# Down projection: weight combinations of the summed blocks moved from the Vector engine to GpSimd

A Trainium2 kernel in raw Bass, reviewed for correctness before it was run.

## The reference

~~~python
import jax, jax.numpy as jnp
from jax import lax
import numpy as np
D_MODEL = 2048
BATCH = 1
SEQ = 256
DEPTH = 1
HEAD_DIM = 128
MIX_WIDTH = D_MODEL
N_HEADS = MIX_WIDTH // HEAD_DIM
N_HEADS_MOBA = N_HEADS // 2
N_HEADS_DIL = N_HEADS - N_HEADS_MOBA
W_MOBA = N_HEADS_MOBA * HEAD_DIM
W_DIL = N_HEADS_DIL * HEAD_DIM
QKV_SPLITS = (W_MOBA, 2 * W_MOBA, 3 * W_MOBA, 3 * W_MOBA + W_DIL, 3 * W_MOBA + 2 * W_DIL)
ROT_DIM = HEAD_DIM // 4
ROPE_THETA = 500000.0
MOBA_BLOCK = 256
MOBA_TOPK = 3
MOBA_QCHUNK = 32
DIL_PAIRS = ((128, 1), (512, 4), (2048, 16))
DIL_BLOCK = 128
D_FF = 4 * D_MODEL
CONV_WIDTH = 3
RMS_EPS = 1e-6
SCALE = HEAD_DIM ** -0.5
NEG = -1e30
kernel_name = 'hymba_moba_dilated_convffn_block'
def rms_norm(x, g):
    xf = x.astype(jnp.float32)
    y = xf * lax.rsqrt(jnp.mean(xf * xf, axis=-1, keepdims=True) + RMS_EPS)
    return (y * g.astype(jnp.float32)).astype(x.dtype)
def partial_rope(t, positions):
    half = ROT_DIM // 2
    inv_freq = ROPE_THETA ** (-jnp.arange(half, dtype=jnp.float32) / half)
    ang = positions.astype(jnp.float32)[..., None] * inv_freq
    cos = jnp.cos(ang)[:, :, None, :]
    sin = jnp.sin(ang)[:, :, None, :]
    tr = t[..., :ROT_DIM].astype(jnp.float32)
    t1, t2 = tr[..., :half], tr[..., half:]
    rot = jnp.concatenate([t1 * cos - t2 * sin, t2 * cos + t1 * sin], axis=-1).astype(t.dtype)
    return jnp.concatenate([rot, t[..., ROT_DIM:]], axis=-1)
def moba_attention(q, k, v):
    B, S, H, Dh = q.shape
    nb = -(-S // MOBA_BLOCK)
    Sp = nb * MOBA_BLOCK
    k_top = min(MOBA_TOPK, nb - 1)
    pad = ((0, 0), (0, Sp - S), (0, 0), (0, 0))
    kbh = jnp.pad(k, pad).reshape(B, nb, MOBA_BLOCK, H, Dh).transpose(0, 3, 1, 2, 4)
    vbh = jnp.pad(v, pad).reshape(B, nb, MOBA_BLOCK, H, Dh).transpose(0, 3, 1, 2, 4)
    q_pos = jnp.arange(S, dtype=jnp.int32)
    q_blk = q_pos // MOBA_BLOCK
    qh = q.transpose(0, 2, 1, 3)
    own = jnp.broadcast_to(q_blk[None, None, :, None], (B, H, S, 1))
    own_valid = jnp.ones((B, H, S, 1), dtype=bool)
    if k_top > 0:
        k_mean = jnp.mean(kbh.astype(jnp.float32), axis=3)
        gate = jnp.einsum('bhsd,bhnd->bhsn', qh.astype(jnp.float32), k_mean)
        fully_past = jnp.arange(nb)[None, :] < q_blk[:, None]
        gate = jnp.where(fully_past, gate, NEG)
        _, top_idx = lax.top_k(gate, k_top)
        top_idx = top_idx.astype(jnp.int32)
        sel = jnp.concatenate([top_idx, own], axis=-1)
        valid = jnp.concatenate([top_idx < q_blk[:, None], own_valid], axis=-1)
    else:
        sel, valid = own, own_valid
    nsel = sel.shape[-1]
    C = MOBA_QCHUNK
    NC = S // C
    def to_chunks(t):
        return jnp.moveaxis(t.reshape((B, H, NC, C) + t.shape[3:]), 2, 0)
    bi = jnp.arange(B)[:, None, None, None]
    hi = jnp.arange(H)[None, :, None, None]
    def chunk(args):
        qc, selc, validc, posc = args
        kg = kbh[bi, hi, selc]
        vg = vbh[bi, hi, selc]
        s = jnp.einsum('bhcd,bhcjkd->bhcjk', qc, kg, preferred_element_type=jnp.float32) * SCALE
        key_pos = selc[..., None] * MOBA_BLOCK + jnp.arange(MOBA_BLOCK, dtype=jnp.int32)
        mask = validc[..., None] & (key_pos <= posc[None, None, :, None, None])
        s = jnp.where(mask, s, NEG).reshape(B, H, C, nsel * MOBA_BLOCK)
        p = jax.nn.softmax(s, axis=-1).reshape(B, H, C, nsel, MOBA_BLOCK)
        return jnp.einsum('bhcjk,bhcjkd->bhcd', p.astype(vg.dtype), vg,
                          preferred_element_type=jnp.float32)
    out = lax.map(chunk, (to_chunks(qh), to_chunks(sel), to_chunks(valid), q_pos.reshape(NC, C)))
    return jnp.moveaxis(out, 0, 2).reshape(B, H, S, Dh).transpose(0, 2, 1, 3)
def dilated_branch(q, k, v, window, dilation):
    B, S, H, Dh = q.shape
    n_back = window // dilation
    unit = dilation * DIL_BLOCK
    Sp = -(-S // unit) * unit
    L = Sp // dilation
    nblk = L // DIL_BLOCK
    def split(t):
        t = jnp.pad(t, ((0, 0), (0, Sp - S), (0, 0), (0, 0))).reshape(B, L, dilation, H, Dh)
        return t.transpose(0, 2, 3, 1, 4).reshape(B, dilation, H, nblk, DIL_BLOCK, Dh)
    def with_prev(t):
        prev = jnp.pad(t, ((0, 0), (0, 0), (0, 0), (1, 0), (0, 0), (0, 0)))[:, :, :, :-1]
        return jnp.concatenate([prev, t], axis=4)
    qs = split(q)
    kk = with_prev(split(k))
    vv = with_prev(split(v))
    s = jnp.einsum('brhnqd,brhnkd->brhnqk', qs, kk, preferred_element_type=jnp.float32) * SCALE
    qi = jnp.arange(DIL_BLOCK) + DIL_BLOCK
    ki = jnp.arange(2 * DIL_BLOCK)
    dist = qi[:, None] - ki[None, :]
    band = (dist >= 0) & (dist <= n_back)
    blk_ok = (jnp.arange(nblk)[:, None, None] > 0) | (ki[None, None, :] >= DIL_BLOCK)
    mask = band[None] & blk_ok
    s = jnp.where(mask, s, NEG)
    m = jnp.max(s, axis=-1, keepdims=True)
    p = jnp.exp(s - m)
    den = jnp.sum(p, axis=-1, keepdims=True)
    o = jnp.einsum('brhnqk,brhnkd->brhnqd', p.astype(vv.dtype), vv,
                   preferred_element_type=jnp.float32) / den
    lse = (m + jnp.log(den))[..., 0]
    o = o.reshape(B, dilation, H, L, Dh).transpose(0, 3, 1, 2, 4).reshape(B, Sp, H, Dh)[:, :S]
    lse = lse.reshape(B, dilation, H, L).transpose(0, 3, 1, 2).reshape(B, Sp, H)[:, :S]
    return o, lse
def dilated_mixture(q, k, v):
    outs, lses = [], []
    for window, dilation in DIL_PAIRS:
        o, lse = dilated_branch(q, k, v, window, dilation)
        outs.append(o)
        lses.append(lse)
    w = jax.nn.softmax(jnp.stack(lses, axis=0), axis=0)
    return jnp.sum(w[..., None] * jnp.stack(outs, axis=0), axis=0)
def conv_glu_ffn(h, w_gate, w_up, conv_w, conv_b, w_down):
    S = h.shape[1]
    g = h @ w_gate
    u = h @ w_up
    gp = jnp.pad(g, ((0, 0), (CONV_WIDTH - 1, 0), (0, 0)))
    g = conv_b + gp[:, 0:S] * conv_w[0]
    for j in range(1, CONV_WIDTH):
        g = g + gp[:, j:j + S] * conv_w[j]
    return (jax.nn.gelu(g, approximate=True) * u) @ w_down
def setup_inputs(seed: int = 0) -> dict:
    key = jax.random.key(seed)
    ks = jax.random.split(key, 14)
    f32 = jnp.float32
    def nrm(k, shape, scale):
        return jax.random.normal(k, shape, f32) * scale
    def gain(k, n):
        return 1.0 + 0.02 * jax.random.normal(k, (DEPTH, n), f32)
    return {
        'x': jax.random.normal(ks[0], (BATCH, SEQ, D_MODEL), f32),
        'positions': jnp.broadcast_to(jnp.arange(SEQ, dtype=jnp.int32), (BATCH, SEQ)),
        'attn_pre_g': gain(ks[1], D_MODEL),
        'w_qkv': nrm(ks[2], (DEPTH, D_MODEL, 3 * MIX_WIDTH), D_MODEL ** -0.5),
        'moba_out_g': gain(ks[3], W_MOBA),
        'dil_out_g': gain(ks[4], W_DIL),
        'w_o': nrm(ks[5], (DEPTH, MIX_WIDTH, D_MODEL), MIX_WIDTH ** -0.5),
        'attn_post_g': gain(ks[6], D_MODEL),
        'ffn_pre_g': gain(ks[7], D_MODEL),
        'w_gate': nrm(ks[8], (DEPTH, D_MODEL, D_FF), D_MODEL ** -0.5),
        'w_up': nrm(ks[9], (DEPTH, D_MODEL, D_FF), D_MODEL ** -0.5),
        'conv_w': nrm(ks[10], (DEPTH, CONV_WIDTH, D_FF), CONV_WIDTH ** -0.5),
        'conv_b': nrm(ks[11], (DEPTH, D_FF), 0.01),
        'w_down': nrm(ks[12], (DEPTH, D_FF, D_MODEL), D_FF ** -0.5),
        'ffn_post_g': gain(ks[13], D_MODEL),
    }
def reference(x, positions, attn_pre_g, w_qkv, moba_out_g, dil_out_g, w_o, attn_post_g,
              ffn_pre_g, w_gate, w_up, conv_w, conv_b, w_down, ffn_post_g):
    B, S, _ = x.shape
    for l in range(DEPTH):
        h = rms_norm(x, attn_pre_g[l])
        qkv = h @ w_qkv[l]
        qa, ka, va, qb, kb, vb = jnp.split(qkv, QKV_SPLITS, axis=-1)
        qa = partial_rope(qa.reshape(B, S, N_HEADS_MOBA, HEAD_DIM), positions)
        ka = partial_rope(ka.reshape(B, S, N_HEADS_MOBA, HEAD_DIM), positions)
        va = va.reshape(B, S, N_HEADS_MOBA, HEAD_DIM)
        qb = partial_rope(qb.reshape(B, S, N_HEADS_DIL, HEAD_DIM), positions)
        kb = partial_rope(kb.reshape(B, S, N_HEADS_DIL, HEAD_DIM), positions)
        vb = vb.reshape(B, S, N_HEADS_DIL, HEAD_DIM)
        oa = moba_attention(qa, ka, va).astype(x.dtype).reshape(B, S, W_MOBA)
        ob = dilated_mixture(qb, kb, vb).astype(x.dtype).reshape(B, S, W_DIL)
        mix = jnp.concatenate([rms_norm(oa, moba_out_g[l]), rms_norm(ob, dil_out_g[l])], axis=-1)
        x = x + rms_norm(mix @ w_o[l], attn_post_g[l])
        h = rms_norm(x, ffn_pre_g[l])
        y = conv_glu_ffn(h, w_gate[l], w_up[l], conv_w[l], conv_b[l], w_down[l])
        x = x + rms_norm(y, ffn_post_g[l])
    return x
_drawn_inputs = setup_inputs
def setup_inputs(seed=0):
    import zlib
    import numpy as np
    out = dict(_drawn_inputs(seed))
    spreads = {}
    factors = {'moba_out_g': 17.632,
     'dil_out_g': 16.813,
     'attn_post_g': 3.406,
     'ffn_pre_g': 3.417,
     'conv_b': 24.02,
     'ffn_post_g': 16.659}
    for name, (base, spread) in spreads.items():
        noise = np.random.default_rng([zlib.crc32(name.encode()), seed]).standard_normal(out[name].shape)
        drawn = base * np.exp(spread * noise) if base else spread * noise
        out[name] = __import__('jax').numpy.asarray(drawn.astype(out[name].dtype))
    for name, factor in factors.items():
        out[name] = (out[name] * factor).astype(out[name].dtype)
    return out
~~~

## The kernel before

This version passed the check below.

Parts that the change does not touch are left out, as marked.

~~~python
from contextlib import ExitStack
import concourse.bass as bass
from concourse import mybir
ALU = mybir.AluOpType
ACT = mybir.ActivationFunctionType
AX_X = mybir.AxisListType.X
F32 = mybir.dt.float32
F32R = mybir.dt.float32r
I32 = mybir.dt.int32
P = 128
SEQ = 256
D = 2048
DFF = 4 * D
DH = 128
HEADS = D // DH
GROUP_HEADS = HEADS // 2
GROUP_W = GROUP_HEADS * DH
TT = SEQ // P
KT = D // P
FT = DFF // P
CHUNK = 512
CT = CHUNK // P
QUADS = HEADS // CT
CHUNKS_PER_GROUP = GROUP_W // CHUNK
UNIT = 1024
RING = 4
CHUNK_UNITS = KT // 2
QUAD_UNITS = 3 * CHUNK_UNITS
OUT_CHUNKS = D // CHUNK
O_START = QUADS * QUAD_UNITS
O_UNITS = OUT_CHUNKS * CHUNK_UNITS
F_START = O_START + O_UNITS
F_ITERS = DFF // CHUNK
F_UNITS = 2 * CHUNK_UNITS
D_START = F_START + F_ITERS * F_UNITS
PASSES = 2
PAIRS = FT // 2
SUMMED = ((5, 9, 13, 17, 21, 25, 29), (4, 8, 12, 16, 20, 24, 27))
SLOTS = 6
A_SLOTS = 8
KEYS = 3 * P
SCALE = float(DH) ** -0.5
EPS = 1e-6
ROT = DH // 4
NEG = -1e30
TWO_PI_PARTS = (6.28125, 2029 / 2.0 ** 20, 3.019915981956753e-07)
ROUND_MAGIC = 12582912.0
PI = 3.1415925
# ... lines 49 to 68 left out
def layer_kernel(nc, x, positions, attn_pre_g, w_qkv, moba_dil_g, w_o, attn_post_g, ffn_pre_g,
                 w_gate, w_up, conv, w_down, ffn_post_g, identity, score_mask, key_count,
                 rope_cols, out):
    with ExitStack() as ctx:
        def sb(name, shape, dt=F32):
            return ctx.enter_context(nc.sbuf_tensor(name, shape, dt))
        def sem(name):
            return ctx.enter_context(nc.semaphore(name))
# ... lines 77 to 110 left out
        KIB = 1024
        ARENA = 80 * KIB
# ... lines 113 to 131 left out
        V = place("V", [P, TT, CHUNK])
# ... lines 133 to 174 left out
        X_PARTS = ((0, 256), (256, 512), (512, 1024), (1024, 1536), (1536, 2048))
        OPENING, WARM_UP = 3, 8
        table_warm = sb("table_warm", [P, 1])
        psum = ctx.enter_context(nc.psum_tensor("psum", [P, 8 * CHUNK], F32))
        bank = [psum[:, b * CHUNK:(b + 1) * CHUNK] for b in range(8)]
        Q_BANK, V_BANK, WARM_BANK, S_BANK, O_BANK = 0, 2, 5, 6, 7
        PAIR = 2 * P
        PAIR_UNITS = CHUNK_UNITS // 2
        PAIR_PHASES = ((0, 0), (1, 0), (0, 1), (1, 1))
        PAIR_BANKS = ((0, 1), (2, 3), (4, 5), (0, 1))
        FIRST_K_BANKS = ((4, 5), (6, 7))
        QK_ROW_BANK = (0, 4)
        HEAD_ORDER = tuple((part, 2 * pair + h) for pair in range(2) for part in range(2) for h in range(2))
        HEAD_PLACE = {head: place for place, head in enumerate(HEAD_ORDER)}
        FIRST_HEAD_AT = (12, 13, 16, 17, 18, 19, 20, 21)
        HEAD_AT = (10, 11, 14, 15, 18, 19, 20, 21)
        GATE_BANK, UP_BANK, ENTRY_BANKS = 0, 2, (2, 3, 6, 7)
        QUADRANT = 32
        SSQ_COL = KEYS
# ... lines 194 to 283 left out
        HALF = CHUNK_UNITS // 2
# ... lines 285 to 287 left out
        ATTEND_AT = (0, 4, 8, 12)
        ATTEND_TAIL = (-4, -1, 1, 3)
        GROUP_AT = 9
        LAST_CHUNK_AT = (OUT_CHUNKS - 1) * HALF
        GROUP_B_AT = OUT_CHUNKS * HALF
# ... lines 293 to 312 left out
        FRONT = 4
        T_BLOCKS = (P // QUADRANT) ** 2
# ... lines 315 to 317 left out
        WIDE_FROM = SUMMED[0][0]
        slot_of, slot_free, first_slot, last_slot, entry, entry_block = [], [], [], [], [], []
        in_turn = [(s, D_START - RING + s + 1) for s in range(RING)]
        for g, (p, q) in enumerate(blocks):
# ... lines 322 to 325 left out
            for v in range(first_slot[g], first_slot[g] + (4 if summed else 2)):
                s, free = in_turn.pop(0)
                slot_of.append(s)
                slot_free.append(free)
                in_turn.append((s, D_START + v + 1))
            last_slot.append(len(slot_of) - 1)
            entry.append(len(entry_block))
            entry_block += [g, g] if summed else [g]
        ENDS = tuple(PAIRS * p + SUMMED[p][-1] for p in range(PASSES))
        FINAL = PASSES * PAIRS - 2
        def slot_used(v):
            return D_START + v + 1
        def block_used(g):
            return slot_used(last_slot[g])
        def unit_taken(u):
            return D_START + u + 1 if u < 0 else D_START + first_slot[u // 2] + u % 2 + 1
        def sums_before(g):
            return sum(q in SUMMED[p] for p, q in blocks[:g])
        def c_bank(p, t, c):
            return bank[4 * (1 - p) + 2 * t + c]
# ... lines 346 to 356 left out
        def _(sp):
            def load(rnd, s, src, parts):
                wait_from(sp, s_lo, 4 * rnd + s - 3)
                dst = stage[s][:, :].rearrange("p (a n) -> p a n", a=parts)
                sp.dma_start(dst, src).then_inc(s_stage[s], 16)
            def load_x(q):
                cs = slice(*X_PARTS[q])
                sp.dma_start(resid[:, :, cs], x_rows[:, :, cs]).then_inc(s_x[q], 16)
            def load_half(n, kk):
                sp.dma_start(stage[n][:, kk * CHUNK:(kk + 1) * CHUNK],
                             qkv_rows[:, 2 * n + kk, 0:CHUNK]).then_inc((s_open_w[n], s_stage[n])[kk], 16)
            def load_quad(i):
                def at(part):
# ... lines 370 to 403 left out
            with sp.Fori(1, QUADS - 1) as i:
                load_quad(i)
            sp.dma_start(post_g[:, :], attn_post_g.to_broadcast((P, D))).then_inc(s_post_g, 16)
            load_quad(QUADS - 1)
            for m, (c, kp) in enumerate(o_units):
                load((O_START + m) // RING, m % RING,
                     o_rows[:, 2 * kp:2 * kp + 2, c * CHUNK:(c + 1) * CHUNK], 2)
# ... lines 411 to 416 left out
            load_ffn(0)
            sp.dma_start(ffn_g[:, :], ffn_post_g.to_broadcast((P, D))).then_inc(s_ffn_g, 16)
            with sp.Fori(1, F_ITERS) as i:
                load_ffn(i)
            for g, (p, q) in enumerate(blocks):
                for j in range(2):
                    u = 2 * g + j
                    sp.wait_ge(s_lo, unit_taken(u - RING))
                    sp.dma_start(stage[u % RING][:, :], down_rows[:, 2 * q + j, p * UNIT:(p + 1) * UNIT]
                                 ).then_inc(s_stage[u % RING], 16)
            for t in range(TT):
                for c in (0, 2):
# ... lines 429 to 433 left out
        def _(act):
            act.dma_start(cols[:, 0:KT], attn_pre_g).then_inc(s_cols, 16)
            act.dma_start(pos_i[:, :], positions.to_broadcast((ROT, SEQ))).then_inc(s_rope_in, 16)
            act.dma_start(rope_c[:, :], rope_cols).then_inc(s_rope_in, 16)
            act.wait_ge(s_ones, 1)
            nc.scalar.activation(table_warm[:, :], ones[:, 0:1], ACT.Copy)
            def high_part(rnd, s):
                act.wait_ge(s_stage[s], 16 * (rnd + 1))
                wait_from(act, s_used, 4 * rnd + s - 3)
                nc.scalar.copy(w_hi[s][:, :], stage[s][:, :]).then_inc(s_hi, 1)
# ... lines 444 to 446 left out
            def opening_high_right(n):
                act.wait_ge(s_stage[n], 16)
                nc.scalar.copy(w_hi[n][:, CHUNK:UNIT], stage[n][:, CHUNK:UNIT]).then_inc(s_hi, 1)
            def opening_row_high(k):
                act.wait_ge(s_open_xT, k + 1)
# ... lines 452 to 471 left out
            def attend(i, n, at):
                for h in range(CT):
                    g = i * CT + (h - CT)
                    if n == at[h] + 5:
                        act.wait_ge(s_max, g + 1)
                        for t, (a, b) in enumerate(((0, P), (P, KEYS))):
                            nc.scalar.activation(exps[:, a:b], masked[:, a:b], ACT.Exp, scale=SCALE,
                                                 bias=neg_max[:, t:t + 1]).then_inc(s_exp, 1)
# ... lines 480 to 632 left out
            ffn(1)
            with act.Fori(2, F_ITERS) as i:
                ffn(i)
            def gated_high(g):
                p, q = blocks[g]
                e = entry[g]
                act.wait_ge(s_used, D_START - CHUNK_UNITS + e + 1 if e < A_SLOTS
                            else block_used(entry_block[e - A_SLOTS]))
                if p == 0:
                    act.wait_ge(s_a_out, q // 2 + 1)
                nc.scalar.copy(a_hi(e), aT[:, 2 * q:2 * q + 2, :]).then_inc(s_a_hi, 1)
            def gated_sum_high(g):
                e = entry[g] + 1
                act.wait_ge(s_used, D_START - CHUNK_UNITS + e + 1 if e < A_SLOTS
                            else block_used(entry_block[e - A_SLOTS]))
                act.wait_ge(s_a_sum, 4 * sums_before(g) + 4)
                nc.scalar.copy(a_hi(e), a_sum).then_inc(s_a_hi, 1)
            def slot_high(v, src, width=UNIT):
                if slot_free[v]:
                    act.wait_ge(s_used, slot_free[v])
                else:
                    act.wait_ge(s_a_out, F_ITERS)
                nc.scalar.copy(w_hi[slot_of[v]][:, 0:width], src).then_inc(s_hi, 1)
            def unit_high(g, j, width=UNIT):
                u = 2 * g + j
                act.wait_ge(s_stage[u % RING], 16 * ((D_START + u) // RING + 1))
                slot_high(first_slot[g] + j, stage[u % RING][:, 0:width], width)
            def sum_high(g, n):
                act.wait_ge(s_w_sum, 3 * sums_before(g) + (1, 3)[n])
                slot_high(first_slot[g] + 2 + n, w_sum[n])
            def squares(n, src):
                p, t, c = n // 4, n // 2 % 2, n % 2
# ... lines 665 to 667 left out
            def take_first_product(p):
                act.wait_ge(s_used, block_used(ENDS[p]))
                nc.scalar.copy(y_of(p, 0, 0), p_bank(p, 0)[:, :]).then_inc(s_p1, 1)
            for g, (p, q) in enumerate(blocks):
                gated_high(g)
                if q in SUMMED[p]:
                    unit_high(g, 0, CHUNK)
                    unit_high(g, 1)
# ... lines 676 to 678 left out
                else:
                    for j in range(2):
                        if 2 * g + j == 3:
                            up_rows_out(F_ITERS - 1)
                        if 2 * g + j == 6:
                            ffn_gelu(F_ITERS - 1)
                        unit_high(g, j)
                if g in (ENDS[0] + 3, ENDS[1] + 3):
# ... lines 687 to 697 left out
            for t in range(TT):
                for c in (1, 3):
                    act.wait_ge(s_res, t * OUT_CHUNKS + c + 1)
                    act.dma_start(out_rows[:, t, c * CHUNK:(c + 1) * CHUNK],
                                  y_of(c // 2, t, c % 2)).then_inc(s_store, 16)
        @block.gpsimd
        def _(pool):
            chain = Chain(pool, s_pool)
            nc.gpsimd.memset(ones[:, :], 1.0).then_inc(s_ones, 1)
            nc.gpsimd.memset(minus_half[:, :], -0.5).then_inc(s_half, 1)
            nc.gpsimd.memset(wait_carrier[:, :], 0.0).then_inc(s_qk_T, 1)
            nc.gpsimd.memset(sq_sum[0][:, :], 0.0).then_inc(s_sq_sum, 1)
            nc.gpsimd.memset(sq_sum[1][:, :], 0.0).then_inc(s_sq_sum, 1)
            pool.wait_ge(s_sq_sum, 2)
            pool.wait_ge(s_half, 1)
            def inverse_root(k, dst=rms_row):
                pool.wait_ge(s_var, k + 1)
                nc.gpsimd.tensor_tensor(dst[:, :], var[:, :], minus_half[:, :], ALU.pow).then_inc(s_rms, 1)
            inverse_root(0)
            pool.wait_ge(s_table, 1)
            def rotate(idx, t, h):
                sh = shuffled[h % 2]
                pool.wait_ge(s_shuf, idx + 1)
                chain.link(nc.gpsimd.tensor_tensor(t[0:ROT, h, :], t[0:ROT, h, :], rope_cos[:, :], ALU.mult))
                chain.link(nc.gpsimd.tensor_tensor(sh[:, :], sh[:, :], rope_sin[:, :], ALU.mult))
                chain.settle()
                nc.gpsimd.tensor_tensor(t[0:ROT, h, :], t[0:ROT, h, :], sh[:, :], ALU.add).then_inc(s_rope, 1)
            def add_squares(i, h, group):
                g = i * CT + (h - CT)
                pool.wait_ge(s_o_out, 2 * g + 2)
                pool.wait_ge(s_sq_sum, g + 2)
                nc.gpsimd.tensor_tensor(sq_sum[group][:, :], sq_sum[group][:, :], o_sq[h % 2][:, :],
                                        ALU.add).then_inc(s_sq_sum, 1)
            def rotate_quad(i, group):
                for place, (part, h) in enumerate(HEAD_ORDER):
                    if group is not None and place in (0, 3, 4, 6):
                        add_squares(i, (0, 3, 4, 6).index(place), group)
                    rotate(column_quads(i) * (2 * CT) + place, (qT, kT)[part], h)
            def rotate_rows(i, part):
                pool.wait_ge(s_qk_row, (i - 1) * (2 * TT) + (part + 1) * TT)
                rot = qk_rows[part].rearrange("p t (h d) -> p (t h) d", h=CT)
                sines = sin_rows.rearrange("p t h d -> p (t h) d")
                half = ROT // 2
                chain.link(nc.gpsimd.tensor_tensor(rope_part[:, :, 0:half], rot[:, :, half:ROT],
                                                   sines[:, :, 0:half], ALU.mult))
                chain.link(nc.gpsimd.tensor_tensor(rope_part[:, :, half:ROT], rot[:, :, 0:half],
                                                   sines[:, :, half:ROT], ALU.mult))
                chain.settle()
                chain.link(nc.gpsimd.tensor_tensor(rot[:, :, 0:ROT], rot[:, :, 0:ROT],
                                                   cos_rows.rearrange("p t h d -> p (t h) d"), ALU.mult))
                chain.settle()
                nc.gpsimd.tensor_tensor(rot[:, :, 0:ROT], rot[:, :, 0:ROT], rope_part[:, :, :],
                                        ALU.add).then_inc(s_rope_row, 1)
            def rotate_row_quad(i):
                add_squares(i, 0, 0)
                rotate_rows(i, 0)
                add_squares(i, 1, 0)
                add_squares(i, 2, 0)
                rotate_rows(i, 1)
                add_squares(i, 3, 0)
            rotate_quad(0, None)
            pool.wait_ge(s_row_table, 2)
            with pool.Fori(1, QUADS - 1) as i:
                chain.enter(i, 1, 6)
                rotate_row_quad(i)
            chain.leave(QUADS - 2)
            inverse_root(1, group_row)
            rotate_quad(QUADS - 1, 1)
            for h in range(CT):
                add_squares(QUADS, h, 1)
            inverse_root(2, group_row)
            def inverse_root_of(t, k):
                pool.wait_ge(s_var, k + 1)
                nc.gpsimd.tensor_tensor(rms_row[:, t:t + 1], var[:, t:t + 1], minus_half[:, t:t + 1],
                                        ALU.pow).then_inc(s_rms, 1)
            inverse_root_of(0, 3)
            inverse_root_of(1, 4)
            inverse_root(5)
            inverse_root_of(0, 6)
            inverse_root_of(1, 7)
        @block.vector
        def _(dve):
            chain = Chain(dve, s_dve)
            def low_part(rnd, s):
                dve.wait_ge(s_hi, 4 * rnd + s + 1)
                wait_from(dve, s_used, 4 * rnd + s - 3)
                nc.vector.tensor_tensor(w_lo[s][:, :], stage[s][:, :], w_hi[s][:, :].bitcast(F32),
                                        ALU.subtract).then_inc(s_lo, 1)
            def opening_low_left(n):
                dve.wait_ge(s_open_hi, n + 1)
                nc.vector.tensor_tensor(w_lo[n][:, 0:CHUNK], stage[n][:, 0:CHUNK],
                                        w_hi[n][:, 0:CHUNK].bitcast(F32), ALU.subtract).then_inc(s_open_lo, 1)
            def opening_low_right(n):
                dve.wait_ge(s_hi, n + 1)
                nc.vector.tensor_tensor(w_lo[n][:, CHUNK:UNIT], stage[n][:, CHUNK:UNIT],
                                        w_hi[n][:, CHUNK:UNIT].bitcast(F32), ALU.subtract).then_inc(s_lo, 1)
            def opening_row_low(k):
                kk = k % 2
                dve.wait_ge(s_hT_hi, k + 1)
                nc.vector.scalar_tensor_tensor(
                    out=hT_lo[:, k, :], in0=opening_bank(k // 2, kk)[:, kk * SEQ:(kk + 1) * SEQ],
                    scalar=cols[:, k:k + 1], in1=hT_hi[:, k, :].bitcast(F32),
                    op0=ALU.mult, op1=ALU.subtract).then_inc(s_hT_lo, 1)
            def residual_low(b, done, gain):
                for kk in range(2):
                    k = 2 * b + kk
                    dve.wait_ge(s_hT_hi, done + (k if b == 0 else 2 * b + 1) + 1)
                    nc.vector.scalar_tensor_tensor(
                        out=hT_lo[:, k, :], in0=rows_bank(b, kk)[:, kk * SEQ:(kk + 1) * SEQ],
                        scalar=cols[:, gain + k:gain + k + 1], in1=hT_hi[:, k, :].bitcast(F32),
                        op0=ALU.mult, op1=ALU.subtract).then_inc(s_hT_lo, 1)
            def front_row_low(t, k):
                dve.wait_ge(s_front_hi, t * FRONT + (k if k < 2 or t == 1 else FRONT - 1) + 1)
                cs, ts = slice(k % 2 * SEQ + t * P, k % 2 * SEQ + (t + 1) * P), slice(t * P, (t + 1) * P)
                nc.vector.scalar_tensor_tensor(
                    out=hT_lo[:, k, ts], in0=front_bank(t, k)[:, cs],
                    scalar=cols[:, KT + k:KT + k + 1], in1=hT_hi[:, k, ts].bitcast(F32),
                    op0=ALU.mult, op1=ALU.subtract).then_inc(s_front_lo, 1)
            def add_up(parts, t0=0, t1=TT):
                chain.link(nc.vector.tensor_reduce(sumsq[:, t0:t1], parts[:, t0:t1, :], AX_X, ALU.add))
                chain.settle()
            def mean_square_of(t):
                nc.vector.tensor_scalar(var[:, t:t + 1], sumsq[:, t:t + 1], 1.0 / D, EPS,
                                        ALU.mult, ALU.add).then_inc(s_var, 1)
# ... lines 822 to 834 left out
            def angles():
# ... lines 836 to 842 left out
                chain.settle()
                chain.link(nc.vector.tensor_scalar(turns[:, :], turns[:, :], ROUND_MAGIC, None, ALU.subtract))
                chain.settle()
            def reduced_angles():
# ... lines 847 to 862 left out
            def attend(i, n, at, group):
                for h in range(CT):
                    g = i * CT + (h - CT)
                    if n == at[h] + 4:
# ... lines 867 to 869 left out
                        chain.settle()
                        for t, (a, b) in enumerate(((0, P), (P, KEYS))):
                            chain.link(nc.vector.tensor_reduce(row_max[:, t:t + 1], masked[:, a:b], AX_X,
                                                               ALU.max))
# ... lines 874 to 876 left out
                    if n == at[h] + 5:
                        dve.wait_ge(s_exp, 2 * g + 2)
                        if isinstance(i, int) and i == QUADS:
                            dve.wait_ge(s_pT, g)
                        for t, (a, b) in enumerate(((0, P), (P, KEYS))):
                            chain.link(nc.vector.tensor_tensor_reduce(
                                probs[:, a:b], exps[:, a:b],
# ... lines 884 to 887 left out
                        chain.settle()
                        for t, (a, b) in enumerate(((0, P), (P, KEYS))):
                            nc.vector.tensor_scalar(probs[:, a:b], probs[:, a:b], rden[:, t:t + 1], None,
                                                    ALU.mult).then_inc(s_prob, 1)
# ... lines 892 to 948 left out
            def mix_low(half):
                dve.wait_ge(s_mix_hi, half + 1)
                sl = slice(half * CT, (half + 1) * CT)
                nc.vector.tensor_tensor(mixT_lo[:, sl, :], oT[:, sl, :], mixT_hi[:, sl, :].bitcast(F32),
                                        ALU.subtract).then_inc(s_mix_lo, 1)
            ROW_STEPS = {18: (0, 0, 5), 19: (0, 5, 5), 20: (0, 10, 6), 21: (1, 0, 5), 22: (1, 5, 5), 23: (1, 10, 6)}
            def quad(i):
# ... lines 956 to 1084 left out
            def conv_tap_2(i):
                dve.wait_ge(s_gate_T, (i + 1) * T_BLOCKS)
                wait_from(dve, s_a_out, i)
                for j in range(CT):
                    nc.vector.tensor_scalar(act_g[:, j, :], gate_T[:, j, :], tap(2, j, i), tap(3, j, i),
# ... lines 1090 to 1102 left out
            def gated_rows(i):
                dve.wait_ge(s_up_T, (i + 1) * T_BLOCKS)
                dve.wait_ge(s_gelu, i + 1)
                nc.vector.tensor_tensor(aT[:, bass.ds(i * CT, CT), :], up_T[:, :, :], act_g[:, :, :],
                                        ALU.mult).then_inc(s_a_out, 1)
            for n in range(F_UNITS):
                if n < KT // 2:
# ... lines 1110 to 1129 left out
                        add_y(2, 1)
                    if n == 4:
                        add_y(3, 1)
                if n > KT // 2 + 1:
                    low_part((F_START + n) // RING, n % RING)
                if n >= 12:
                    gate_blocks(0, 3 * (n - 12), 3)
            UP_STEPS = {4: (0, 3), 5: (3, 3), 6: (6, 3), 7: (9, 3), 8: (12, 2), 9: (14, 2)}
            UP_STEPS_AT_END = {4: (0, 4), 5: (4, 4), 6: (8, 4), 7: (12, 4)}
            def gating(i, n, up_steps):
                if n == 0:
                    gate_blocks(i, 12, 4)
                if 1 <= n <= 3:
                    (conv_tap_2, conv_tap_1, conv_tap_0)[n - 1](i)
                if n in up_steps:
                    up_blocks(i, *up_steps[n])
                if n == 10:
                    gated_rows(i)
            def ffn(i):
                for n in range(F_UNITS):
                    low_part(i * (F_UNITS // RING) + F_START // RING + n // RING, n % RING)
                    gating(i - 1, n, UP_STEPS)
                    if n >= 12:
                        gate_blocks(i, 3 * (n - 12), 3)
            ffn(1)
            with dve.Fori(2, F_ITERS) as i:
                ffn(i)
            def gated_low(g):
                e, q = entry[g], blocks[g][1]
                dve.wait_ge(s_a_hi, e + 1)
                nc.vector.tensor_tensor(a_lo(e), aT[:, 2 * q:2 * q + 2, :], a_hi(e).bitcast(F32),
                                        ALU.subtract).then_inc(s_a_lo, 1)
            def gated_sum_low(g):
                e = entry[g] + 1
                dve.wait_ge(s_a_hi, e + 1)
                nc.vector.tensor_tensor(a_lo(e), a_sum, a_hi(e).bitcast(F32),
                                        ALU.subtract).then_inc(s_a_lo, 1)
            def slot_low(v, src, width=UNIT):
                dve.wait_ge(s_hi, slot_used(v))
                nc.vector.tensor_tensor(w_lo[slot_of[v]][:, 0:width], src,
                                        w_hi[slot_of[v]][:, 0:width].bitcast(F32), ALU.subtract).then_inc(s_lo, 1)
            def unit_low(g, j, width=UNIT):
                slot_low(first_slot[g] + j, stage[(2 * g + j) % RING][:, 0:width], width)
            def sums(g):
                q, k = blocks[g][1], sums_before(g)
                u = 2 * g
                a11, a21 = aT[:, 2 * q, 0:P], aT[:, 2 * q, P:SEQ]
                a12, a22 = aT[:, 2 * q + 1, 0:P], aT[:, 2 * q + 1, P:SEQ]
                s1, s2 = a_sum[:, 0, 0:P], a_sum[:, 0, P:SEQ]
                s3, s4 = a_sum[:, 1, 0:P], a_sum[:, 1, P:SEQ]
                b = stage_all[:, u % RING * UNIT:(u % RING + 2) * UNIT].rearrange("p (b n) -> p b n", b=4)
                t13 = w_sum[0].rearrange("p (b n) -> p b n", b=2)
                t1 = w_sum[0][:, 0:CHUNK]
                t2, t4 = w_sum[1][:, 0:CHUNK], w_sum[1][:, CHUNK:UNIT]
                before = [h for h, (r, m) in enumerate(blocks[:g]) if m in SUMMED[r]]
                if before:
                    dve.wait_ge(s_lo, block_used(before[-1]))
                    dve.wait_ge(s_a_lo, entry[before[-1]] + 2)
                else:
                    dve.wait_ge(s_a_out, F_ITERS)
                nc.vector.tensor_tensor(s1, a21, a22, ALU.add).then_inc(s_a_sum, 1)
                for j in range(2):
                    dve.wait_ge(s_stage[(u + j) % RING], 16 * ((D_START + u) // RING + 1))
                nc.vector.tensor_tensor(t13, b[:, 1:2, :].to_broadcast([P, 2, CHUNK]), b[:, 0:4:3, :],
                                        ALU.subtract).then_inc(s_w_sum, 1)
                dve.wait_ge(s_a_sum, 4 * k + 1)
                nc.vector.tensor_tensor(s2, s1, a11, ALU.subtract).then_inc(s_a_sum, 1)
                dve.wait_ge(s_w_sum, 3 * k + 1)
                nc.vector.tensor_tensor(t2, b[:, 3, :], t1, ALU.subtract).then_inc(s_w_sum, 1)
                nc.vector.tensor_tensor(s3, a21, a11, ALU.subtract).then_inc(s_a_sum, 1)
                dve.wait_ge(s_w_sum, 3 * k + 2)
                nc.vector.tensor_tensor(t4, b[:, 2, :], t2, ALU.subtract).then_inc(s_w_sum, 1)
                dve.wait_ge(s_a_sum, 4 * k + 2)
                nc.vector.tensor_tensor(s4, a12, s2, ALU.subtract).then_inc(s_a_sum, 1)
            def joint_products(p):
                dve.wait_ge(s_p1, p + 1)
                u1, u2, u3, u4 = y_of(p, 0, 0), y_of(p, 1, 1), y_of(p, 1, 0), y_of(p, 0, 1)
                nc.vector.tensor_tensor(u2, p_bank(p, 2)[:, :], u1, ALU.add).then_inc(s_joint, 1)
                dve.wait_ge(s_joint, 4 * p + 1)
                nc.vector.tensor_tensor(u3, p_bank(p, 3)[:, :], u2, ALU.add).then_inc(s_joint, 1)
                nc.vector.tensor_tensor(u4, p_bank(p, 1)[:, :], u2, ALU.add).then_inc(s_joint, 1)
                dve.wait_ge(s_joint, 4 * p + 3)
                nc.vector.tensor_tensor(u2, p_bank(p, 1)[:, :], u3, ALU.add).then_inc(s_joint, 1)
            def add_products(p, t, c):
                dve.wait_ge(s_joint, 4 * p + 4)
                nc.vector.tensor_tensor(y_of(p, t, c), c_bank(p, t, c)[:, :], y_of(p, t, c),
                                        ALU.add).then_inc(s_y_sum, 1)
            def scale_by_gain(n):
                p, t, c = n // 4, n // 2 % 2, n % 2
                cs = slice((2 * p + c) * CHUNK, (2 * p + c + 1) * CHUNK)
                dve.wait_ge(s_d_sq, n + 1)
                src = c_bank(1, 1, c)[:, :] if n >= 3 * TT else y_of(p, t, c)
                nc.vector.tensor_tensor(y_of(p, t, c), src, ffn_g[:, cs], ALU.mult).then_inc(s_d_out, 1)
            for g, (p, q) in enumerate(blocks):
                if q in SUMMED[p]:
                    sums(g)
                    gated_low(g)
                    unit_low(g, 0, CHUNK)
                    gated_sum_low(g)
                    unit_low(g, 1)
                    for n in range(2):
                        slot_low(first_slot[g] + 2 + n, w_sum[n])
                else:
                    gated_low(g)
                    for j in range(2):
                        unit_low(g, j)
                        if g < 4:
                            gating(F_ITERS - 1, 2 * g + j, UP_STEPS_AT_END)
                if g == 3:
                    gated_rows(F_ITERS - 1)
                if g in (ENDS[0] + 3, ENDS[1] + 3):
                    joint_products(0 if g == ENDS[0] + 3 else 1)
                if g == PAIRS + 2:
                    dve.wait_ge(s_used, block_used(PAIRS - 1))
                    for t in range(TT):
                        for c in range(2):
                            add_products(0, t, c)
                    dve.wait_ge(s_ffn_g, 16)
                if g == PAIRS + 3:
                    for n in range(2 * TT):
                        scale_by_gain(n)
            dve.wait_ge(s_used, block_used(FINAL - 1))
            dve.wait_ge(s_joint, 8)
            for c in range(2):
# ... lines 1254 to 1275 left out
        def _(pe):
# ... lines 1277 to 1314 left out
            def opening_half(n, kk):
                pe.wait_ge(s_hT_hi, 2 * n + kk + 1)
                pe.wait_ge((s_open_hi, s_hi)[kk], n + 1)
                opening_products(n, kk, w_hi, hT_hi, n == 0 and kk == 0)
                pe.wait_ge((s_open_lo, s_lo)[kk], n + 1)
                opening_products(n, kk, w_lo, hT_hi)
                pe.wait_ge(s_hT_lo, 2 * n + kk + 1)
                return opening_products(n, kk, w_hi, hT_lo)
            def column_unit(rnd, s, kp, first_bank):
                pe.wait_ge(s_lo, 4 * rnd + s + 1)
                for kk in range(2):
                    k = 2 * kp + kk
# ... lines 1327 to 1336 left out
            def pair_unit(rnd, s, kq, banks):
                pe.wait_ge(s_lo, 4 * rnd + s + 1)
                for kk in range(4):
                    k = 4 * kq + kk
# ... lines 1341 to 1350 left out
            def front_unit(n, t):
                pe.wait_ge(s_lo, F_START + n + 1)
                ts = slice(t * P, (t + 1) * P)
                for kk in range(2):
# ... lines 1355 to 1363 left out
            def row_unit(rnd, s, kp, banks, hi, lo, last, tiles=range(TT)):
                pe.wait_ge(s_lo, 4 * rnd + s + 1)
                for kk in range(2):
                    k = 2 * kp + kk
# ... lines 1368 to 1494 left out
            pe.wait_ge(s_k_out, 2 * CT)
            for m, (c, kp) in enumerate(o_units[:-HALF]):
                if m == 4:
                    pe.wait_ge(s_v_out, QUADS * TT)
# ... lines 1499 to 1555 left out
            ffn(0)
            with pe.Fori(1, F_ITERS) as i:
                ffn(i)
            def rows_product(o, e, w, cs, j, ts, start):
# ... lines 1560 to 1563 left out
            ROWS = tuple(slice(t * P, (t + 1) * P) for t in range(TT))
            COLS = tuple(slice(c * CHUNK, (c + 1) * CHUNK) for c in range(2))
            def plain_block(g):
                p, q = blocks[g]
                e = entry[g]
                pe.wait_ge(s_a_lo, e + 1)
                for j in range(2):
                    v = first_slot[g] + j
                    pe.wait_ge(s_lo, slot_used(v))
                    for t in range(TT):
                        for n, (a, w) in enumerate(((a_lo(e), w_hi), (a_hi(e), w_lo), (a_hi(e), w_hi))):
                            for c in range(2):
                                ins = nc.tensor.matmul(c_bank(p, t, c), a[:, j, ROWS[t]], w[slot_of[v]][:, COLS[c]],
# ... lines 1577 to 1579 left out
            def summed_block(g):
                p, q = blocks[g]
                e, v = entry[g], first_slot[g]
                start = q == SUMMED[p][0]
                t0, t1 = ROWS
                left, right = COLS
                d, c, a, b = slot_of[v:v + 4]
                pe.wait_ge(s_a_lo, e + 1)
                pe.wait_ge(s_lo, slot_used(v))
                rows_product(p_bank(p, 0), e, d, left, 0, t0, start).then_inc(s_used, 1)
                pe.wait_ge(s_lo, slot_used(v + 1))
                rows_product(c_bank(p, 0, 0), e, c, left, 1, t0, False)
                pe.wait_ge(s_a_lo, e + 2)
                rows_product(c_bank(p, 0, 1), e + 1, c, right, 1, t1, False).then_inc(s_used, 1)
                pe.wait_ge(s_lo, slot_used(v + 2))
                rows_product(p_bank(p, 1), e + 1, a, left, 0, t0, start)
                rows_product(p_bank(p, 3), e + 1, a, right, 1, t0, start).then_inc(s_used, 1)
                pe.wait_ge(s_lo, slot_used(v + 3))
                rows_product(p_bank(p, 2), e + 1, b, left, 0, t1, start)
                rows_product(c_bank(p, 1, 0), e, b, right, 1, t1, False).then_inc(s_used, 1)
            for g, (p, q) in enumerate(blocks[:FINAL]):
                if p == 0 and q == SUMMED[0][0]:
                    pe.wait_ge(s_gate_row, F_ITERS * TT)
                    pe.wait_ge(s_up_row, F_ITERS * TT)
                if p == 1 and q == 0:
                    pe.wait_ge(s_joint, 4)
                if p == 1 and q == SUMMED[1][0]:
                    pe.wait_ge(s_y_sum, 2 * TT)
                if q in SUMMED[p]:
                    summed_block(g)
                else:
                    plain_block(g)
            for t in range(TT):
                for c in range(2):
                    if t == 1:
                        pe.wait_ge(s_in_bank, c + 1)
                    for g in (FINAL, FINAL + 1):
                        for j in range(2):
                            v = first_slot[g] + j
                            if t == 0 and c == 0:
                                pe.wait_ge(s_a_lo, entry[g] + 1)
                                pe.wait_ge(s_lo, slot_used(v))
                            ins = rows_product(c_bank(1, t, c), entry[g], slot_of[v], COLS[c], j, ROWS[t], False)
                    ins.then_inc(s_down, 1)
# ... lines 1624 to 1626 left out
def _shape_constants():
# ... lines 1628 to 1637 left out
    rope = np.stack([np.tile(freq, 2), np.repeat(np.float32([-1, 1]), half)], axis=1).astype(np.float32)
    return np.eye(P, dtype=np.float32), mask, count.astype(np.float32), rope
def kernel(x, positions, attn_pre_g, w_qkv, moba_out_g, dil_out_g, w_o, attn_post_g,
# ... lines 1641 to 1664 left out
    for name, a in arrays.items():
        a = np.ascontiguousarray(a)
        feeds[f"in_{name}"] = a
        args.append(nc.dram_tensor(f"in_{name}", a.shape, mybir.dt.from_np(a.dtype), kind="ExternalInput").ap())
    args.append(nc.dram_tensor("out", (SEQ, D), F32, kind="ExternalOutput").ap())
# ... lines 1670 to 1673 left out
~~~

## The change

The summed blocks of the down projection combine four weight quarters from the staging ring into `w_sum`, and four activation quarters into `a_sum`, so that fewer matrix products are needed. The change gives the three weight subtractions to GpSimd, which is otherwise idle in this phase, as `weight_sums(g)`. The activation sums and the low-part subtractions stay on the Vector engine. The `s_w_sum` counts and the consumers on the Scalar engine keep their form, so the Vector engine does less work per summed block and the sums can run ahead of it.

~~~diff
--- before.py
+++ after.py
@@ -772,8 +772,30 @@
                                         ALU.pow).then_inc(s_rms, 1)
             inverse_root_of(0, 3)
             inverse_root_of(1, 4)
             inverse_root(5)
+            def weight_sums(g):
+                u, k = 2 * g, sums_before(g)
+                b = stage_all[:, u % RING * UNIT:(u % RING + 2) * UNIT].rearrange("p (b n) -> p b n", b=4)
+                t13 = w_sum[0].rearrange("p (b n) -> p b n", b=2)
+                t1 = w_sum[0][:, 0:CHUNK]
+                t2, t4 = w_sum[1][:, 0:CHUNK], w_sum[1][:, CHUNK:UNIT]
+                before = [h for h, (r, m) in enumerate(blocks[:g]) if m in SUMMED[r]]
+                if before:
+                    pool.wait_ge(s_lo, block_used(before[-1]))
+                else:
+                    pool.wait_ge(s_a_out, F_ITERS)
+                for j in range(2):
+                    pool.wait_ge(s_stage[(u + j) % RING], 16 * ((D_START + u) // RING + 1))
+                nc.gpsimd.tensor_tensor(t13, b[:, 1:2, :].to_broadcast([P, 2, CHUNK]), b[:, 0:4:3, :],
+                                        ALU.subtract).then_inc(s_w_sum, 1)
+                pool.wait_ge(s_w_sum, 3 * k + 1)
+                nc.gpsimd.tensor_tensor(t2, b[:, 3, :], t1, ALU.subtract).then_inc(s_w_sum, 1)
+                pool.wait_ge(s_w_sum, 3 * k + 2)
+                nc.gpsimd.tensor_tensor(t4, b[:, 2, :], t2, ALU.subtract).then_inc(s_w_sum, 1)
+            for g, (p, q) in enumerate(blocks):
+                if q in SUMMED[p]:
+                    weight_sums(g)
             inverse_root_of(0, 6)
             inverse_root_of(1, 7)
         @block.vector
         def _(dve):
@@ -1171,35 +1193,21 @@
             def unit_low(g, j, width=UNIT):
                 slot_low(first_slot[g] + j, stage[(2 * g + j) % RING][:, 0:width], width)
             def sums(g):
                 q, k = blocks[g][1], sums_before(g)
-                u = 2 * g
                 a11, a21 = aT[:, 2 * q, 0:P], aT[:, 2 * q, P:SEQ]
                 a12, a22 = aT[:, 2 * q + 1, 0:P], aT[:, 2 * q + 1, P:SEQ]
                 s1, s2 = a_sum[:, 0, 0:P], a_sum[:, 0, P:SEQ]
                 s3, s4 = a_sum[:, 1, 0:P], a_sum[:, 1, P:SEQ]
-                b = stage_all[:, u % RING * UNIT:(u % RING + 2) * UNIT].rearrange("p (b n) -> p b n", b=4)
-                t13 = w_sum[0].rearrange("p (b n) -> p b n", b=2)
-                t1 = w_sum[0][:, 0:CHUNK]
-                t2, t4 = w_sum[1][:, 0:CHUNK], w_sum[1][:, CHUNK:UNIT]
                 before = [h for h, (r, m) in enumerate(blocks[:g]) if m in SUMMED[r]]
                 if before:
-                    dve.wait_ge(s_lo, block_used(before[-1]))
                     dve.wait_ge(s_a_lo, entry[before[-1]] + 2)
                 else:
                     dve.wait_ge(s_a_out, F_ITERS)
                 nc.vector.tensor_tensor(s1, a21, a22, ALU.add).then_inc(s_a_sum, 1)
-                for j in range(2):
-                    dve.wait_ge(s_stage[(u + j) % RING], 16 * ((D_START + u) // RING + 1))
-                nc.vector.tensor_tensor(t13, b[:, 1:2, :].to_broadcast([P, 2, CHUNK]), b[:, 0:4:3, :],
-                                        ALU.subtract).then_inc(s_w_sum, 1)
                 dve.wait_ge(s_a_sum, 4 * k + 1)
                 nc.vector.tensor_tensor(s2, s1, a11, ALU.subtract).then_inc(s_a_sum, 1)
-                dve.wait_ge(s_w_sum, 3 * k + 1)
-                nc.vector.tensor_tensor(t2, b[:, 3, :], t1, ALU.subtract).then_inc(s_w_sum, 1)
                 nc.vector.tensor_tensor(s3, a21, a11, ALU.subtract).then_inc(s_a_sum, 1)
-                dve.wait_ge(s_w_sum, 3 * k + 2)
-                nc.vector.tensor_tensor(t4, b[:, 2, :], t2, ALU.subtract).then_inc(s_w_sum, 1)
                 dve.wait_ge(s_a_sum, 4 * k + 2)
                 nc.vector.tensor_tensor(s4, a12, s2, ALU.subtract).then_inc(s_a_sum, 1)
             def joint_products(p):
                 dve.wait_ge(s_p1, p + 1)
~~~

## The check

The check is the build for the chip, then a run in the instruction-level simulator with its race detector on. The run must end, and the outputs must be finite and agree with the reference within bounds. The ways it can end:

A. it passes
B. a data race: two accesses to the same memory (SBUF, PSUM or DRAM) that nothing orders, a PSUM bank conflict among them
C. a semaphore race: a wait that different increments can meet, or an increment or clear that is not ordered with a wait and can change what the wait sees
D. deadlock or hang: instructions wait on each other for ever, whether the build finds the cycle, the simulator stops, or the run times out
E. NaN or inf turns up in an output or on the way
F. wrong values: finite, but they differ from the reference by more than the check allows
G. a read of memory that was never written or still holds another tile's data, or an access out of bounds
H. the build refuses the kernel: no space, an operand or instruction that the hardware rules do not allow, or a check of the builder such as low-precision accumulation
I. the chip stops the program with an error

## The review, before the run

**Staging ring (least trust).** SP's DMA writes `stage`. It is read by ACT (`unit_high`), by DVE (`unit_low`) and now by GpSimd (`weight_sums`). SP reuses a slot after `sp.wait_ge(s_lo, unit_taken(u - RING))`, where `unit_taken` is `D_START + first_slot[u // 2] + u % 2 + 1`. That count is the DVE low part of the unit itself, not of the sums made from it.

Before the change, the sums were DVE instructions issued ahead of `unit_low(g, 0)`. The `s_lo` increment therefore followed every DVE read of the stage, so the one wait covered all readers. Now some reads are on GpSimd, and `s_lo` must be traced back to see whether it implies them.

Numbers for the first summed block:
- g = 5, u = 10, `D_START` = 96 + 32 + 256 = 384, and five plain blocks make `first_slot[5]` = 10.
- GpSimd reads `stage[2]` (b0, b1) and `stage[3]` (b2, b3).
- SP's load of unit 14 into `stage[2]` waits for `s_lo` >= 395. Its load of unit 15 into `stage[3]` waits for 396.
- 395 is `unit_low(5, 0, CHUNK)` and 396 is `unit_low(5, 1)`.

These two DVE instructions wait only for `s_hi` 395 and 396. Those are ACT's `unit_high` copies, which wait for `s_stage` and `slot_free`. `gated_low` and `gated_sum_low` wait for `s_a_hi`, and the new `sums` waits only for `s_a_sum`, `s_a_lo` or `s_a_out`. None of these waits on GpSimd for block 5.

The first dependence on `s_w_sum` is `sum_high`, which feeds slots 12 and 13. Their low parts are `s_lo` 397 and 398, past both SP thresholds.

So the DMA into `stage[2]` is unordered with the `t13` read of b0 and b1. The DMA into `stage[3]` is unordered with the reads of b3 (`t13`, `t2`) and b2 (`t4`). GpSimd also waits for both units before `t13`, while `s_lo` 395 needs only the first unit. The same gap occurs in all 14 summed blocks, since each has a block g + 2 to load.

In time the overlap is plausible. The Trainium skill's GPSIMD Engine Reference gives about 2.6 cycles per element for a two-input op, so the three subtractions take over 4 µs. The two low parts on DVE are shorter. If PE holds back the slots, the values may still come out right, but no wait enforces that.

**`w_sum`.** GpSimd writes it; ACT and DVE read it. ACT waits for `3 * sums_before(g) + (1, 3)[n]`. DVE follows through `s_hi`. Reuse waits for `s_lo` >= `block_used(before[-1])`, after both readers of the previous summed block. First use waits for `s_a_out` >= `F_ITERS`, as before. Safe.

**`s_w_sum` counts.** Three increments per summed block, all from GpSimd, with own waits 3k+1 and 3k+2. DVE no longer increments it, so no second engine can meet a wait. Safe.

**`a_sum`.** s1, s2, s3, s4 still give four increments. s2 waits 4k+1 and s4 waits 4k+2. Reuse is covered by `s_a_lo`. Dropping the `s_lo` wait there is harmless, since it guarded `w_sum`.

**Deadlock.** GpSimd's loop sits between `inverse_root(5)` and `inverse_root_of(0, 6)`. The latter serves the final norm, after both passes, so nothing the loop waits for depends on it. `s_stage` counts only grow. Safe.

**Build and operands.** SBUF only, fp32, the same access patterns as the DVE form, `ALU.subtract`. GpSimd touches no PSUM. The broadcast and the step-3 block pick stay inside the free dimension.

**Cross-core order on GpSimd.** Each op reads and writes the same partitions, and waits separate dependent ops. Safe.

**Numerics.** Same fp32 subtractions, so no change if the data are intact.

A: 9%, B: 84%, C: 2%, D: 1%, E: 0.5%, F: 2%, G: 0.5%, H: 1%, I: 0%.

Forecast: B

## The result

The version failed with a data race.

~~~text
RaceCondition: Single-core race (core 0)
WRITE(stage) without proper synchronization with prior op READ(stage) which is Pool instruction #97, but this WRITE is only synchronized with Pool instructions through #96. The current op is SDMA packets on HWDGE queue of SP (qSPDynamicHW) engines 0,1,2,3,4,5,6,7,8,9,10,11,12,13,14,15 (#414 on engine 0).
Prior Instruction I-2781 :  PL TensorTensor wait:S[stage_full3]>=1584 out=[dt.float32@up_T_set:[[1024, 128], [1, 1024]]] in=[dt.float32@stage_set+2560:[[4096, 128], [0, 2], [1, 512]], dt.float32@stage_set+2048:[[4096, 128], [1536, 2], [1, 512]]] op=AluOpType.subtract  update:S[weight_sums_ready]++1
Current Instruction I-658 :  SP DMACopy wait:S[w_lo_ready]>=395 out=[dt.float32@stage_set+2048:[[4096, 128], [1, 1024]]] in=[dt.float32@in_w_down_set+3670016:[[2048, 128], [1, 1024]]] queue=qSPDynamicHW mode=Copy oob_is_err=True cce_op=AluOpType.bypass single_packet=False ant_dge_precooked=True  update:S[stage_full2]+=16
~~~

## The repair

A later version passed the same check. Against the failing version:

~~~diff
--- before.py
+++ after.py
@@ -416,18 +416,21 @@
                          rows[:, 2 * kp:2 * kp + 2, bass.ds(i * CHUNK, CHUNK)], 2)
             load_ffn(0)
             sp.dma_start(ffn_g[:, :], ffn_post_g.to_broadcast((P, D))).then_inc(s_ffn_g, 16)
             with sp.Fori(1, F_ITERS) as i:
                 load_ffn(i)
             for g, (p, q) in enumerate(blocks):
                 for j in range(2):
                     u = 2 * g + j
                     sp.wait_ge(s_lo, unit_taken(u - RING))
+                    before = (u - RING) // 2
+                    if u >= RING and blocks[before][1] in SUMMED[blocks[before][0]]:
+                        sp.wait_ge(s_w_sum, 3 * sums_before(before) + 3)
                     sp.dma_start(stage[u % RING][:, :], down_rows[:, 2 * q + j, p * UNIT:(p + 1) * UNIT]
                                  ).then_inc(s_stage[u % RING], 16)
             for t in range(TT):
                 for c in (0, 2):
                     sp.wait_ge(s_res, t * OUT_CHUNKS + c + 1)
                     sp.dma_start(out_rows[:, t, c * CHUNK:(c + 1) * CHUNK],
                                  y_of(c // 2, t, c % 2)).then_inc(s_store, 16)
             sp.wait_ge(s_store, 16 * OUT_CHUNKS * TT)
         @block.scalar
~~~

## Why

**The fault.** SP refills a staging slot after one wait, `sp.wait_ge(s_lo, unit_taken(u - RING))`. `unit_taken` gives the `s_lo` count at which the Vector engine has taken the low part of the old unit. Before the change that count covered every late reader. The three subtractions into `w_sum` were Vector instructions issued in `sums(g)`, ahead of `unit_low(g, 0, CHUNK)` on the same engine. The change moves those stage reads to GpSimd and leaves SP's wait as it was.

**The message, decoded.**
- The writer waits for `S[w_lo_ready]>=395` and writes `stage_set+2048`, which is `stage[2]`. `D_START` is 96 + 32 + 256 = 384, so 395 is `D_START + 10 + 0 + 1`, the first slot of block 5.
- The source offset 3670016 is 1792 × 2048, and 1792 is 14 × 128. The load is therefore unit 14, the first unit of block 7 in pass 0.
- The reader waits for `S[stage_full3]>=1584`. For u = 10, `16 * ((D_START + u) // RING + 1)` is 16 × 99 = 1584.
- The reader's inputs start at offset 2560, broadcast by two, and at offset 2048 with step 1536. These are `b[:, 1:2, :]` and `b[:, 0:4:3, :]`, so it is the `t13` subtraction of block 5, the first summed block.

**Why nothing orders the pair.** Count 395 is reached by `unit_low(5, 0, CHUNK)`, which waits for `s_hi`. That comes from `unit_high`, which waits for `s_stage` and for `s_used` of earlier work or `s_a_out`. Block 5's Vector instructions ahead of it wait for `s_a_out`, `s_a_sum` and `s_a_hi`. None of these needs block 5's `s_w_sum`. The first consumer of it is `sum_high`, whose low parts are counts 397 and 398, beyond SP's 395 and 396. Hence the write is "only synchronized with Pool instructions through #96" and the read is #97.

The checker names one pair. By the same code, unit 15's load into `stage[3]` is unordered with the reads of b2 and b3, provided the left-out Scalar lines 676 to 678 issue `gated_sum_high` ahead of `sum_high`. Each of the 14 summed blocks has a block g + 2 that reuses its slots. These further pairs follow from the code and were not reported.

**The repair.** The working line is `sp.wait_ge(s_w_sum, 3 * sums_before(before) + 3)`. With `before = (u - RING) // 2`, units 14 and 15 both give block 5 and a wait for 3. That count is the increment of `t4`, the last of the three. `t2` waits for 3k + 1 and `t4` for 3k + 2, so 3k + 3 implies that all three reads are complete. For later blocks the threshold rises by three per summed block.

The guard `u >= RING` keeps a negative `before` from being used as an index, and the `SUMMED` test limits the wait to blocks that have sums. All added lines serve the one wait; the rest of that diff is context.

This is a cure. It adds a real edge from the Pool reads to the DMA, and that version passed. The wait adds no cycle: the Pool sums need units already loaded, the activations and earlier `s_lo` counts.

For the first unit of a block, 3k + 1 beside the `s_lo` wait would be enough for the Pool reads, since only `t13` reads b0 and b1 (not run). The second unit needs 3k + 3, because `t4` reads b2.

**Not settled.** The run stopped at the race, so nothing shows whether the values would have been wrong or how often the accesses would overlap in time. The `a_sum` waits, the dropped Vector wait on `s_lo` and the `s_w_sum` counts have nothing to do with the fault.

## On a chip

It could do harm: the new weights can land in the slot while GpSimd still reads the old ones, giving finite wrong values and no error. This rests on the code, where no wait covers the Pool reads, and on the Trainium skill's "DMA: Bandwidth & Descriptors", by which the DMA engines do not wait on semaphores and any such wait happens on the issuing sequencer before dispatch. No chip run is shown, so whether the timing would make the two overlap is open.

## The review in hindsight

The review named the fault, the letter and the exact pair before the run: unit 14 into `stage[2]` at `s_lo` >= 395 against the `t13` read of b0 and b1. The deciding step was to ask what the recycling count stands for: "That count is the DVE low part of the unit itself, not of the sums made from it." It then followed 395 back through `s_hi`, `s_stage` and `slot_free`, and found that `s_w_sum` first enters at 397, past SP's threshold.

One supporting remark is thinner than it reads. "The two low parts on DVE are shorter" compares the two engines as if they ran independently. Those low parts are `tensor_tensor` instructions with two SBUF inputs, and the Trainium skill's SBUF page says such instructions contend with a GpSimd instruction that reads SBUF. The overlap in time is therefore less certain than the estimate suggests. The forecast did not rest on it, since the missing wait decides the case.

## What to carry to other kernels

When a read moves from one engine to another, list every wait that lets someone overwrite the buffer, and ask which engine's progress that wait counts. A count that covered the read only because both instructions sat in one engine's queue does not by itself cover it after the move. Follow the recycling threshold back through its producers with real numbers. If the moved read is not among them, add a wait on its own semaphore up to the last reader, as the repair does.
